# A change to a kernel

A Trainium2 kernel in raw Bass. Each change is traced through the code before it is run; then its result is given, and at the end why.

## The inputs

From the reference program:

~~~python
D_MODEL = 1024
BATCH = 1
SEQ = 512
DEPTH = 1
MIX_WIDTH = D_MODEL
ATTN_WIDTH = D_MODEL // 2
GDN_WIDTH = MIX_WIDTH - ATTN_WIDTH
DIFF_HEAD_DIM = 128
DIFF_QK_DIM = DIFF_HEAD_DIM // 2
DIFF_HEADS = ATTN_WIDTH // DIFF_HEAD_DIM
ATTN_BLOCK = 128
GDN_HEAD_DIM = 128
GDN_HEADS = GDN_WIDTH // GDN_HEAD_DIM
CONV_WIDTH = 4
GDN_CHUNK = 64
IN_COLS = 3 * ATTN_WIDTH + 4 * GDN_WIDTH + 2 * GDN_HEADS
N_KEYS = 128
N_EXPERTS = N_KEYS * N_KEYS
PEER_HEADS = 8
PEER_TOPK = 16
PEER_KEY_DIM = 256
PEER_HALF = PEER_KEY_DIM // 2
PEER_BLOCK = 128
MOD_CHUNKS = 6
NORM_EPS = 1e-6
NEG_INF = -1e30
kernel_name = "hymba_diffattn_gdn_peer_layer"
_drawn_inputs = setup_inputs
def setup_inputs(seed: int = 0) -> dict:
    key = jax.random.key(seed)
    ks = jax.random.split(key, 24)
    D = D_MODEL
    def nrm(k, shape, scale):
        return jax.random.normal(k, shape, jnp.float32) * scale
    dt = jnp.exp(jax.random.uniform(ks[10], (DEPTH, GDN_HEADS), jnp.float32,
                                    minval=math.log(1e-3), maxval=math.log(1e-1)))
    return {
        "x": nrm(ks[0], (BATCH, SEQ, D), 1.0),
        "c": nrm(ks[1], (BATCH, D), 1.0),
        "w_mod": nrm(ks[2], (DEPTH, D, MOD_CHUNKS * D), 0.5 * D ** -0.5),
        "b_mod": nrm(ks[3], (DEPTH, MOD_CHUNKS * D), 0.01),
        "pre_mix_gain": 1.0 + nrm(ks[4], (DEPTH, D), 0.02),
        "post_mix_gain": 1.0 + nrm(ks[5], (DEPTH, D), 0.02),
        "pre_ffn_gain": 1.0 + nrm(ks[6], (DEPTH, D), 0.02),
        "post_ffn_gain": 1.0 + nrm(ks[7], (DEPTH, D), 0.02),
        "w_in": nrm(ks[8], (DEPTH, D, IN_COLS), D ** -0.5),
        "conv_w": nrm(ks[9], (DEPTH, CONV_WIDTH, 3 * GDN_WIDTH), CONV_WIDTH ** -0.5),
        "a_log": jnp.log(jax.random.uniform(ks[11], (DEPTH, GDN_HEADS), jnp.float32,
                                             minval=1.0, maxval=16.0)),
        "dt_bias": dt + jnp.log(-jnp.expm1(-dt)),
        "lambda_q1": nrm(ks[12], (DEPTH, DIFF_QK_DIM), 0.1),
        "lambda_k1": nrm(ks[13], (DEPTH, DIFF_QK_DIM), 0.1),
        "lambda_q2": nrm(ks[14], (DEPTH, DIFF_QK_DIM), 0.1),
        "lambda_k2": nrm(ks[15], (DEPTH, DIFF_QK_DIM), 0.1),
        "attn_norm_gain": 1.0 + nrm(ks[16], (DEPTH, DIFF_HEAD_DIM), 0.02),
        "gdn_norm_gain": 1.0 + nrm(ks[17], (DEPTH, GDN_HEAD_DIM), 0.02),
        "w_out": nrm(ks[18], (DEPTH, MIX_WIDTH, D), MIX_WIDTH ** -0.5),
        "w_query": nrm(ks[19], (DEPTH, D, PEER_HEADS * PEER_KEY_DIM), D ** -0.5),
        "sub_keys": nrm(ks[20], (DEPTH, PEER_HEADS, 2, N_KEYS, PEER_HALF), PEER_HALF ** -0.5),
        "expert_down": nrm(ks[21], (DEPTH, N_EXPERTS, D), D ** -0.5),
        "expert_up": nrm(ks[22], (DEPTH, N_EXPERTS, D), D ** -0.5),
    }
def setup_inputs(seed=0):
    import zlib
    import numpy as np
    out = dict(_drawn_inputs(seed))
    spreads = {}
    factors = {'post_ffn_gain': 8.0, 'lambda_q2': 4.591, 'gdn_norm_gain': 3.018}
    for name, (base, spread) in spreads.items():
        noise = np.random.default_rng([zlib.crc32(name.encode()), seed]).standard_normal(out[name].shape)
        drawn = base * np.exp(spread * noise) if base else spread * noise
        out[name] = __import__('jax').numpy.asarray(drawn.astype(out[name].dtype))
    for name, factor in factors.items():
        out[name] = (out[name] * factor).astype(out[name].dtype)
    return out
~~~

## The kernel

This version passes the check below. Parts that the changes do not touch are left out, as marked.

~~~python
import math
from contextlib import ExitStack
import concourse.bass as bass
from concourse import mybir
F32 = mybir.dt.float32
F32R = mybir.dt.float32r
BF16 = mybir.dt.bfloat16
I32 = mybir.dt.int32
U32 = mybir.dt.uint32
ALU = mybir.AluOpType
ACT = mybir.ActivationFunctionType
AX_X = mybir.AxisListType.X
P = 128
D = 1024
SEQ = 512
KD = D // P
NB = SEQ // P
H = 4
HD = 128
QK = 64
CH = 64
NCH = SEQ // CH
# ... lines 23 to 28 left out
N_TILES = 128
T_VA, T_Z, T_KQ, T_GDN, T_OUT, T_QUERY = 0, 4, 8, 16, 28, 36
SLOT0 = T_KQ + 2
N_MOD = 48
T_DOWN = 52
T_UP = T_DOWN + N_TILES
T_ALL = T_UP + N_TILES
# ... lines 36 to 42 left out
ROWS = 8
PICKS = PH * TOPK
# ... lines 45 to 50 stand in the diff
def mod_order(m):
    half, r = divmod(m, 24)
    return (3 * half + r % 2, r // 2) if r < 16 else (3 * half + 2, r - 16)
def build(nc, x, c, mod_tiles, mod_bias_col, gain_cols, in_tiles,
          ba_w, conv_col, a_log, dt_bias, lambdas, head_gain_cols, out_tiles, query_tiles, keys_t,
          expert_tiles, out):
    act_dram = nc.dram_tensor("act_scratch", (N_TILES, P, SEQ), F32).ap()
    gate_flat = nc.dram_tensor("gate_scratch", (CELLS + NG * P * PICKS,), F32).ap()
    gate_dram = gate_flat[0:CELLS].rearrange("(n p t) -> n p t", n=N_TILES, p=P)
    x1_dram = nc.dram_tensor("x1_scratch", (NB, P, D), F32).ap()
    with ExitStack() as ctx:
        def sem(name):
            return ctx.enter_context(nc.semaphore(name))
        cursor = [17408]
        def at(name, shape, dt, offset=None):
            size = 2 if dt == BF16 else 4
            for n in shape[1:]:
                size *= n
            offset = cursor[0] if offset is None else offset
            cursor[0] = offset + (size + 31) // 32 * 32
            assert cursor[0] <= 229344, (name, cursor[0])
            return nc.alloc_sbuf_tensor_at(name, shape, dt, offset=offset)
# ... lines 73 to 75 left out
        gaincol = at("gaincol", [P, 4, KD], F32)
        modbcol = at("modbcol", [P, 6, KD], F32)
# ... lines 78 to 80 left out
        gate_m_at = cursor[0]
        gate_m = at("gate_m", [P, D], F32)
        gate_f = at("gate_f", [P, D], F32)
        raw = at("raw", [P, RAW, D], F32)
        whi = at("whi", [P, SPLIT, D], F32R)
        wlo = at("wlo", [P, SPLIT, D], F32R)
        acts = cursor[0]
        act_hi = at("act_hi", [P, KD, SEQ], F32R)
        act_lo = at("act_lo", [P, KD, SEQ], F32R)
        phase = cursor[0]
        xn = at("xn", [P, NB, D], F32)
        kbeg = at("kbeg", [P, NB, 512], F32, phase)
        kdec = at("kdec", [P, NB, 512], F32)
        modx = at("modx", [P, 4, D], F32, phase)
        l2r = at("l2r", [P, 8, SEQ], F32, phase)
        modr = at("modr", [P, 8, D], F32)
        cursor[0] -= 4 * D * 4
        onat = at("onat", [P, NB, D], F32, cursor[0] - 4 * D * 4)
        xs2 = at("xs2", [P, NB, D], F32, cursor[0] - 4 * D * 4)
        kq = cursor[0]
# ... lines 101 to 108 stand in the diff
        Tm = at("Tm", [P, NB, 512], F32)
        TT = at("TT", [P, NB, 512], F32)
        PM = at("PM", [P, NB, 512], F32)
        after_t = cursor[0]
        bias = at("bias", [P, 2, 512], F32, t_base)
# ... lines 114 to 117 left out
        wk = at("wk", [P, 4, 512], F32, t_base + 2 * 512 * 4)
        vbeta = at("vbeta", [P, NB, 512], F32, after_t)
        c_row = at("c_row", [P, D], F32, after_t + D * 4)
# ... lines 121 to 123 left out
        ones = at("ones", [P, P], F32, cursor[0] - 512 * 4)
        mrow = at("mrow", [P, 576], F32, cursor[0] + 3 * P * 4)
        gsm = at("gsm", [P, 288], F32)
        baw = at("baw", [P, KD, 8], F32)
        modcol = at("modcol", [P, 6, KD], F32)
        gcol = at("gcol", [P, 2, KD], F32)
        baT = at("baT", [8, SEQ], F32, kq + 2 * H * SEQ * 4 - SEQ * 4)
# ... lines 131 to 137 left out
        egT = at("egT", [P, NB, 512], F32, cursor[0] - NB * 512 * 4)
        gB = at("gB", [P, 16, P], F32, cursor[0] - NB * 512 * 4)
# ... lines 140 to 169 left out
        bank = [ctx.enter_context(nc.psum_tensor(f"bank{i}", [P, 512], F32)) for i in range(8)]
        cursor[0] = phase
        S = at("S", [P, NB, 2 * PH, P], F32)
# ... lines 173 to 178 stand in the diff
        wlo4 = at("wlo4", [P, WSLOT, D], F32R)
        late = cursor[0]
        aout = at("aout", [P, 2, SEQ], F32)
# ... lines 182 to 199 left out
        cursor[0] = phase
# ... lines 201 to 209 left out
        assert cursor[0] <= phase + 32 * 1024
        rows = at("rows", [P, ROWS, D], F32, phase + 32 * 1024)
        x1 = at("x1", [P, NB, D], F32, late)
        yo = at("yo", [P, NB, D], F32)
        ysp = at("ysp", [P, D], F32)
# ... lines 215 to 224 left out
        s_modl = [sem(f"mod_then_act_landed{i}") for i in range(4)]
        s_modl += [sem(f"mod_then_gates_landed{i}") for i in range(4)]
        s_modu = sem("mod_used")
        s_pool = sem("pool_consts")
        s_xij = sem("masks_made")
        s_cc = sem("c_silu")
# ... lines 231 to 247 left out
        s_gcol = sem("gate_columns")
        s_gsp = sem("gate_rows")
        s_gate = sem("gate_rows_copied")
# ... lines 251 to 266 left out
        s_av = sem("attn_values")
        s_oa = sem("attn_out_copied")
# ... lines 269 to 289 left out
        s_uw = sem("gdn_uw")
# ... lines 291 to 323 left out
        s_gexp = sem("topk_exp")
        s_zm = sem("zeros_made")
# ... lines 326 to 333 stand in the diff
        s_x1l = sem("x1_landed")
        s_idx = sem("sparse_picks_ready")
# ... lines 336 to 341 left out
        s_ygf = sem("expert_output_gated")
        s_ym = sem("y_mean_square")
# ... lines 344 to 349 stand in the diff
        @block.sync
        def _(sp):
            dq = sp.dma_start
            dq(c_row[:], c.partition_broadcast(P)).then_inc(s_crow, 16)
            for b in range(NB):
                dq(xn[:, b, :], x[b]).then_inc(s_x, 16)
            for dst, src in [(gaincol[:], gain_cols), (modbcol[:], mod_bias_col), (baw[:], ba_w)]:
                dq(dst, src).then_inc(s_c, 16)
            def load_mod(m):
                if m == 16:
# ... lines 360 to 369 stand in the diff
                    sp.wait_ge(s_lo, n - RAW + 1)
                dq(raw[:, n % RAW, :], src).then_inc(s_raw[n % RAW], 16)
            for m in range(16):
                load_mod(m)
                if m in (7, 9, 11, 13):
                    load_raw((m - 7) // 2, in_tiles[(m - 7) // 2])
            for dst, src in [(mrow[:, 0:48], conv_col),
# ... lines 377 to 379 left out
                             (lam_in, lambdas.partition_broadcast(P))]:
# ... lines 381 to 387 stand in the diff
            gate_cells = gate_flat[0:CELLS].rearrange("(p q) -> p q", p=P)
# ... lines 389 to 396 stand in the diff
            for n in range(4):
                load_raw(T_QUERY + n, query_tiles[n])
            for b in range(NB):
                sp.wait_ge(s_x1[b], 1)
                dq(x1_dram[b], xn[:, b, :]).then_inc(s_x1o, 16)
            sp.wait_ge(s_hlo, 2 * KD)
            sp.wait_ge(s_x1o, 16 * NB)
# ... lines 404 to 408 left out
            def down_tiles(t0, count):
                with sp.Fori(0, count // 4) as i:
                    for j in range(4):
                        t = i * 4 + (t0 + j)
                        sp.wait_ge(s_act, t + 1)
                        dq(act_dram[t], aout[:, j % 2, :]).then_inc(s_ast[j % 2], 16)
                        sp.wait_ge(s_lo, t + (T_DOWN + AHEAD - RAW + 1))
                        slot = (T_DOWN + AHEAD + j) % RAW
                        dq(raw[:, slot, :], expert_tiles[t + AHEAD]).then_inc(s_raw[slot], 16)
# ... lines 418 to 424 stand in the diff
            for r in range(2):
                sp.wait_ge(s_ast[r], 16 * 4)
            for r in range(RAW):
                gates_in(r, r)
            down_tiles(N_TILES - 4, 4)
            for r in range(2):
                sp.wait_ge(s_ast[r], 16 * (N_TILES // 2))
            def up_tile(t, j, raw_more, gates_more):
                slot = (T_UP + AHEAD + j) % RAW
                if raw_more:
                    sp.wait_ge(s_lo, t + (T_UP + AHEAD - RAW + 1))
                    dq(raw[:, slot, :], expert_tiles[t + (N_TILES + AHEAD)]).then_inc(s_raw[slot], 16)
                if gates_more:
                    sp.wait_ge(s_cf, t + RAW)
                    gates_in(t + 2 * RAW - 1, (j + RAW - 1) % RAW)
            for r in range(RAW - 1):
                sp.wait_ge(s_cf, r + 1)
                gates_in(r + RAW, r)
            with sp.Fori(0, N_TILES // 4 - 2) as i:
# ... lines 444 to 447 left out
            for t in range(N_TILES - 8, N_TILES):
                up_tile(t, t % 4, t + AHEAD < N_TILES, t + 2 * RAW - 1 < N_TILES)
            for b in FINISH:
                sp.wait_ge(s_yo[b], 1)
                dq(out[b], yo[:, b, :]).then_inc(s_out, 16)
            sp.wait_ge(s_out, 16 * NB)
        @block.gpsimd
        def _(pool):
# ... lines 456 to 459 left out
            g.iota(xij[:, 0, :], pattern=[[0, P]], base=0, channel_multiplier=1)
            g.iota(xij[:, 1, :], pattern=[[1, P]], base=0, channel_multiplier=0)
            g.iota(rel[:], pattern=[[-1, 512]], base=384, channel_multiplier=1,
                   allow_small_or_imprecise_dtypes=True)
            g.iota(iota16[:], pattern=[[1, TOPK]], base=0, channel_multiplier=0,
                   allow_small_or_imprecise_dtypes=True)
            g.iota(iotaN[:], pattern=[[1, P]], base=0, channel_multiplier=0,
                   allow_small_or_imprecise_dtypes=True)
            g.iota(tokcol, pattern=[[P, NB]], base=0, channel_multiplier=1,
                   allow_small_or_imprecise_dtypes=True)
            g.drain()
            g.affine_select(out=ident[:], in_=ident[:], compare_op=ALU.not_equal, fill=1.0, base=0,
# ... lines 472 to 510 left out
            pool.wait_ge(s_uw, NB)
# ... lines 512 to 525 left out
            for b in (0, 2):
                pool.wait_ge(s_yg, b // 2 + 1)
                g.tensor_tensor(xn[:, b, :], xn[:, b, :], xs2[:, b, :], ALU.add).then_inc(s_x1[b], 1)
# ... lines 529 to 536 left out
            pool.wait_ge(s_zst, 16 * TD * P // (NB * SEQ))
# ... lines 538 to 566 left out
            for r in range(2):
                pool.wait_ge(s_ast[r], 16 * (N_TILES // 2))
# ... lines 569 to 573 left out
            for b in (0, 2):
                pool.wait_ge(s_ygf, b // 2 + 1)
                g.tensor_tensor(yo[:, b, :], yo[:, b, :], x1[:, b, :], ALU.add).then_inc(s_yo[b], 1)
        @block.scalar
        def _(act):
            sc = nc.scalar
            def hi(n):
                raw_wait(act, n)
                if n >= T_DOWN:
                    sc.copy(whi4[:, n % WSLOT, :], raw[:, n % RAW, :]).then_inc(s_hi, 1)
                    return
                if n >= SPLIT:
# ... lines 586 to 592 stand in the diff
                              ACT.Square, accum_out=ssq[:, b:b + 1]).then_inc(s_ssq, 1)
                act.wait_ge(s_ssq, b + 1)
# ... lines 595 to 601 left out
            sc.copy(baw_hi[:], baw[:]).then_inc(s_bas, 1)
            act.wait_ge(s_xij, 1)
            def shifted(half, buf):
                for k in range(KD + 1):
                    if k < KD and (half == 0 or k % 2 == 0):
# ... lines 607 to 610 left out
                        sc.activation(buf[:, k % 4, :], bank[4 + k % 4 if half else 6 + k % 2][:], ACT.Identity,
                                      bias=bcol[:, half, k:k + 1],
                                      scale=acol[:, half, k:k + 1]).then_inc(s_hf, 1)
                    if k >= 1:
# ... lines 615 to 620 left out
                        sc.copy(act_hi[:, k - 1, :], buf[:, (k - 1) % 4, :]).then_inc(s_hhi, 1)
# ... lines 622 to 627 left out
            for b in range(NB):
                sc.copy(va[:, b, :], bank[b][:]).then_inc(s_nat, 1)
# ... lines 630 to 632 left out
            for b in range(NB):
                sc.activation(zs[:, b, :], bank[4 + b][:], ACT.Silu).then_inc(s_nat, 1)
            def kq_copy(n):
                act.wait_ge(s_used, n + 1)
                h = (n - T_KQ) // 2
                dst, scale = (qaT, QK ** -0.5) if (n - T_KQ) % 2 else (kaT, 1.0)
                sc.mul(dst[:, h, :], bank[n % 2][:], scale).then_inc(s_kq, 1)
# ... lines 640 to 646 left out
            sc.activation(g16(G_BETA), g16(G_BETA), ACT.Exp, scale=-1.0)
            sc.activation(g16(G_SP), g16(G_AY), ACT.Exp, scale=-1.0)
# ... lines 649 to 659 left out
            def copy_t(i):
                act.wait_ge(s_pt, i + 1)
                if i >= 2:
                    act.wait_ge(s_av, i - 1)
                n = (i % NB + 1) * P
                sc.copy(pT[:, i % 2, 0:n], bank[6][:, 0:n]).then_inc(s_ptc, 1)
            for s in range(T_OUT - SLOT0):
# ... lines 667 to 673 left out
                if s in (10, 14):
                    g = (s - 10) // 4
                    act.wait_ge(s_conv, 4 * g + 4)
# ... lines 677 to 683 stand in the diff
            for n in range(8):
                act.wait_ge(s_l2, n + 1)
                sc.activation(l2r[:, L2_ORDER[n], :], bank[SUM_BANK[n]][:], ACT.Ln,
                              bias=eps_t).then_inc(s_l2r, 1)
            for n in range(8):
                act.wait_ge(s_l2r, n + 1)
                r = l2r[:, L2_ORDER[n], :]
                sc.activation(r, r, ACT.Exp, scale=-0.5).then_inc(s_l2e, 1)
            for t in range(NB):
                act.wait_ge(s_du[t % 2], t // 2 + 1)
                sc.activation(LM[:, t, :], LM[:, t, :], ACT.Exp, scale=-1.0).then_inc(s_de, 1)
# ... lines 695 to 702 left out
            for t in range(NB):
                act.wait_ge(s_LT, t + 1)
                sc.copy(LT[:, t, :], bank[t][:]).then_inc(s_LTc, 1)
            act.wait_ge(s_conv, 12)
            sc.activation(qkvT[:, 8:12, :], qkvT[:, 8:12, :], ACT.Silu).then_inc(s_silu, 1)
            for k in range(1, 6):
                for t in range(NB):
# ... lines 710 to 713 left out
                    sc.copy(PM[:, t, :], bank[t % 2][:]).then_inc(s_pc, 1)
                    if 2 <= n < 4 * NB + 2:
                        m = n - 2
                        act.wait_ge(s_tr, m + 1)
                        sc.copy(TT[:, m % NB, :], bank[4 + m % 2][:]).then_inc(s_tc, 1)
            for t in range(NB):
                act.wait_ge(s_uw, t + 1)
                if t == 0:
                    act.wait_ge(s_qg, 1)
                sc.copy(u[:, t, :], bank[2 * (t % 2)][:])
                sc.copy(wT[:, t, :], bank[2 * (t % 2) + 1][:]).then_inc(s_uwc, 1)
# ... lines 725 to 731 stand in the diff
                    last = sc.activation(TT[:, b, (g % H) * HD:(g % H + 1) * HD],
                                         onat[:, b, g * HD:(g + 1) * HD], ACT.Square,
                                         accum_out=o_ms[:, 8 * b + g:8 * b + g + 1])
                return last
            gate_copy(0)
# ... lines 737 to 740 left out
            for c in range(NCH):
                t = c // 2
# ... lines 743 to 750 stand in the diff
                if c == 1:
                    act.wait_ge(s_ams, 1)
# ... lines 753 to 758 left out
            for k in range(KD):
# ... lines 760 to 763 left out
                sc.activation(act_hi[:, k, :], bank[6 + k % 2][:], ACT.Identity, scale=g).then_inc(s_ohi, 1)
# ... lines 765 to 784 left out
            def x1_square(b):
                act.wait_ge(s_x1[b], 1)
                sc.activation(osq[:, b * D:(b + 1) * D], xn[:, b, :], ACT.Square,
# ... lines 788 to 805 left out
            for n in range(16):
# ... lines 807 to 809 left out
                sc.copy(qTs[:, n % 2, :], bank[n % 4][:]).then_inc(s_qT, 1)
                hi(T_QUERY + n + 2)
            def hi_of_down(i, j, t0):
                n = T_DOWN + 3 + t0 + j
                act.wait_ge(s_raw[n % RAW], i * 16 + 16 * (n // RAW + 1))
                sc.copy(whi4[:, n % WSLOT, :], raw[:, n % RAW, :]).then_inc(s_hi, 1)
# ... lines 816 to 820 left out
            def down_tiles(t0, count):
                with act.Fori(0, count // 4) as i:
                    for j in range(4):
                        hi_of_down(i, j, t0)
                        gelu_of(i, j, t0)
# ... lines 826 to 833 left out
            at_tile = 4
            for b in range(NB):
# ... lines 836 to 842 stand in the diff
            for j in range(4):
                hi_of_down(0, j, N_TILES - 4)
                gelu_of(0, j, N_TILES - 4)
                if j >= 1:
                    round_coef(j - 1, j - 1)
            def up_ahead(t, i, j, more):
                if more:
# ... lines 850 to 853 left out
                    sc.copy(whi4[:, n % WSLOT, :], raw[:, n % RAW, :]).then_inc(s_hi, 1)
            with act.Fori(0, N_TILES // 4 - 1) as i:
                for j in range(4):
                    up_ahead(i * 4 + j, i, j, True)
            up_ahead(N_TILES - 4, N_TILES // 4 - 1, 0, True)
# ... lines 859 to 879 left out
        def _(pe):
            mm = nc.tensor.matmul
            def split_wait(n):
                pe.wait_ge(s_lo, n + 1)
            def column_tile(slot, out_bank, h_low=None, whi=whi, wlo=wlo):
                for k in range(KD):
# ... lines 886 to 888 left out
                    mm(out_bank[:], whi[:, slot, w], act_hi[:, k, :], start=(k == 0), stop=False)
# ... lines 890 to 964 left out
            def values(i):
# ... lines 966 to 972 left out
                last.then_inc(s_av, 1)
# ... lines 974 to 1001 left out
            def blk(t):
                return slice(t * P, (t + 1) * P)
# ... lines 1004 to 1008 left out
            mm(bank[7][:, 0:16], masks[:, M_U, :], g16(G_LOG), start=True, stop=True).then_inc(s_gc, 1)
# ... lines 1010 to 1065 left out
            def level_t(n):
# ... lines 1067 to 1081 left out
                for h in range(H):
                    if k < 4:
                        last = mm(bank[2 + t % 2][:, hs(h)], TT[:, t, hs(h)], PM[:, t, hs(h)],
                                  start=True, stop=True)
                    else:
                        last = mm(bank[4 + t % 2][:, hs(h)], PM[:, t, hs(h)], TT[:, t, hs(h)],
# ... lines 1088 to 1108 left out
            for t in range(NB):
# ... lines 1110 to 1115 left out
                for h in range(H):
                    mm(bank[2 * (t % 2)][:, hs(h)], TT[:, t, hs(h)], vbeta[:, t, hs(h)], start=True, stop=True)
                for h in range(H):
                    last = mm(bank[2 * (t % 2) + 1][:, hs(h)], kbeg[:, t, hs(h)], TT[:, t, hs(h)],
                              start=True, stop=True)
# ... lines 1121 to 1127 stand in the diff
            gate_row(0)
            pe.wait_ge(s_uwc, NB)
            for c in range(NCH):
# ... lines 1131 to 1134 left out
                for h in range(H):
                    off = h * HD + CH * (c % 2)
                    last = mm(bank[0][r, hs(h)], wT[:, t, off:off + CH], state[:, hs(h)], start=True, stop=True)
# ... lines 1138 to 1142 left out
                for h in range(H):
                    mm(bank[2 + c % 2][r, hs(h)], qkvT[:, h, tok], state[:, hs(h)], start=(h == 0),
                       stop=False, skip_group_check=True)
                pe.wait_ge(s_vn, c + 1)
                if c < NCH - 1:
                    for h in range(H):
                        last = mm(bank[1][:, hs(h)], kdec[r, t, hs(h)], vnew[r, hs(h)], start=True, stop=True)
                    last.then_inc(s_kv, 1)
                for h in range(H):
                    off = h * HD + CH * (c % 2)
# ... lines 1153 to 1162 stand in the diff
                if k == 4:
                    pe.wait_ge(s_on, NB)
                if k >= 2:
                    pe.wait_ge(s_olo, k - 1)
                for b in range(NB):
                    last = nc.tensor.transpose(bank[6 + k % 2][:, blk(b)], onat[:, b, blk(k)], ident[:])
# ... lines 1169 to 1184 left out
            for k in range(KD):
# ... lines 1186 to 1190 left out
                for b in range(NB):
                    last = nc.tensor.transpose(bank[4 + k % 4][:, blk(b)], xs2[:, b, blk(k)], ident[:])
                last.then_inc(s_xT, 1)
            def key_scores(n):
# ... lines 1195 to 1199 left out
                for b in range(NB):
                    last = mm(bank[4 + n % 2][:, blk(b)], qTs[:, n % 2, blk(b)], keys[:, n, :],
# ... lines 1202 to 1211 left out
            def down_tile(i, j, free):
                t = i * 4 + j
                pe.wait_ge(s_lo, t + (T_DOWN + 1))
                if free:
                    pe.wait_ge(s_act, t - 3)
                column_tile(j, bank[DOWN_BANK[j]], None, whi4, wlo4)
            for j in range(4):
# ... lines 1219 to 1227 stand in the diff
                for b in range(NG):
                    a = blk(b)
                    if start and b == 2:
                        pe.wait_ge(s_act, N_TILES)
                    for half in range(2):
                        w = slice(half * 512, (half + 1) * 512)
                        o = bank[2 * b + half][:]
                        mm(o, chi[:, j % WSLOT, a], whi4[:, j % WSLOT, w], start=start, stop=False,
                           skip_group_check=True)
                        mm(o, chi[:, j % WSLOT, a], wlo4[:, j % WSLOT, w], start=False, stop=False,
                           skip_group_check=True)
                        last = mm(o, clo[:, j % WSLOT, a], whi4[:, j % WSLOT, w], start=False, stop=stop,
# ... lines 1240 to 1245 left out
            with pe.Fori(1, N_TILES // 4 - 1) as i:
                for j in range(4):
                    up_tile(i * 4 + j, j, False, False)
            for t in range(N_TILES - 4, N_TILES):
                up_tile(t, t % 4, False, t == N_TILES - 1)
        @block.vector
        def _(dve):
# ... lines 1253 to 1273 left out
            tt(masks[:, M_U, :], masks[:, M_U, :], ident[:], ALU.add)
# ... lines 1275 to 1285 left out
            ts(negm[:], rel[:], 0.0, NEG, ALU.is_lt, ALU.mult).then_inc(s_xij, 1)
            def mod_tile(m):
# ... lines 1288 to 1300 stand in the diff
                w = slice(k0, k1)
                tt(bcol[:, half, w], modcol[:, 3 * half, w], modbcol[:, 3 * half, w], ALU.add)
                tt(acol[:, half, w], modcol[:, 3 * half + 1, w], modbcol[:, 3 * half + 1, w], ALU.add)
# ... lines 1304 to 1316 stand in the diff
                   ALU.subtract).then_inc(s_hlo, 1)
            dve.wait_ge(s_c, 16 * 3)
            for r in range(4):
                for m in range(4 * r, 4 * r + 4):
                    mod_tile(m)
                    if m == 1:
                        dve.wait_ge(s_ssq, NB)
                        ts(rstd, ssq, 1.0 / D, EPS, ALU.mult, ALU.add).then_inc(s_msq, 1)
# ... lines 1325 to 1327 left out
                mod_columns(0, 2 * r, 2 * r + 2)
                if r >= 1:
                    low(0, 2 * r - 2, wk)
                    low(0, 2 * r - 1, wk)
            low(0, KD - 2, wk)
# ... lines 1333 to 1340 stand in the diff
                ps = bank[n % 2]
                ts(o, ps[:], conv_w[:, n, 3:4], None, ALU.mult)
                for j in (2, 1, 0):
                    s = 3 - j
                    v.drain()
                    last = stt(out=o[:, s:], in0=ps[:, 0:SEQ - s], scalar=conv_w[:, n, j:j + 1],
                               in1=o[:, s:], op0=ALU.mult, op1=ALU.add)
# ... lines 1348 to 1352 left out
            v.drain()
            v.tensor_reduce(lam[:, 0:2], l64[:, 0:2, :], AX_X, ALU.add).then_inc(s_lam, 1)
# ... lines 1355 to 1362 stand in the diff
            ts(lam[:, 2:3], lam[:, 2:3], LAMBDA_INIT, -1.0, ALU.add, ALU.mult)
            dve.wait_ge(s_ba, 1)
# ... lines 1365 to 1368 left out
            tt(th(g16(G_Y)), ba[:, :, 4:8], dt4.unsqueeze(1).to_broadcast([P, NB, H]), ALU.add)
# ... lines 1370 to 1373 left out
            ts(g16(G_BETA), g16(G_BETA), 1.0, None, ALU.add)
            stt(out=g16(G_SP), in0=g16(G_Y), scalar=0.0, in1=g16(G_SP), op0=ALU.max, op1=ALU.add)
# ... lines 1376 to 1379 left out
            def biased(i):
                h, b = divmod(i, NB)
                n = (b + 1) * P
                if b == 0:
                    stt(out=bias[:, h % 2, :], in0=rel[:], scalar=-(2.0 ** (-8.0 * (h + 1) / H)),
                        in1=negm[:], op0=ALU.mult, op1=ALU.add)
# ... lines 1386 to 1389 left out
                for m in range(2):
                    v.tensor_tensor_reduce(out=pr[:, i % 2, m, 0:n], in0=bank[2 + 2 * (i % 2) + m][:, 0:n],
                                           in1=bias[:, h % 2, 512 - n:512], scale=1.0, scalar=-3e38,
                                           op0=ALU.add, op1=ALU.max, accum_out=asm[:, i % 2, m:m + 1])
                v.drain()
                ts(asm[:, i % 2, 2:4], asm[:, i % 2, 0:2], -1.0, None, ALU.mult).then_inc(s_mx, 1)
            def difference(i):
# ... lines 1397 to 1404 left out
                stt(out=pr[:, i % 2, 0, 0:n], in0=pr[:, i % 2, 1, 0:n], scalar=a[:, 1:2],
                    in1=pr[:, i % 2, 0, 0:n], op0=ALU.mult, op1=ALU.add).then_inc(s_pd, 1)
            def attn_out(i):
                h, b = divmod(i, NB)
                dve.wait_ge(s_av, i + 1)
# ... lines 1410 to 1414 left out
            for s in range(T_OUT - SLOT0):
# ... lines 1416 to 1423 left out
                if T_GDN <= SLOT0 + s < T_OUT:
# ... lines 1425 to 1435 stand in the diff
            v.drain()
# ... lines 1437 to 1509 left out
            def mean_squares(t):
                dve.wait_ge(s_osq, t + 1)
                rows = o_ms[:, 8 * t + 4:8 * t + 8]
                ts(rows, rows, 1.0 / HD, EPS, ALU.mult, ALU.add).then_inc(s_oms, 1)
# ... lines 1514 to 1517 left out
            def normed_heads(t):
# ... lines 1519 to 1521 left out
                v.reciprocal(rows, rows)
# ... lines 1523 to 1528 stand in the diff
                r = slice(CH * (c % 2), CH * (c % 2) + CH)
                dve.wait_ge(s_wS, c + 1)
                tt(vnew[r, :], u[r, t, :], bank[0][r, :], ALU.subtract).then_inc(s_vn, 1)
                if c == 1:
                    dve.wait_ge(s_asq, 1)
                    ts(heads(0), heads(0), 1.0 / HD, EPS, ALU.mult, ALU.add).then_inc(s_ams, 1)
# ... lines 1535 to 1539 left out
                if c < NCH - 1:
                    dve.wait_ge(s_car, c + 1)
                    dve.wait_ge(s_kv, c + 1)
                    tt(state[:], carried, bank[1][:], ALU.add).then_inc(s_st, 1)
                if c >= 2 and c % 2 == 0:
                    gated_heads(t - 1)
                if c >= 3 and c % 2 == 1:
                    normed_heads(t - 1)
# ... lines 1548 to 1557 stand in the diff
                v.drain()
                ts(rstd[:, b:b + 1], rstd[:, b:b + 1], 1.0 / D, EPS, ALU.mult, ALU.add).then_inc(s_ym, 1)
# ... lines 1560 to 1563 left out
            def y_gated(b):
                for half in range(2):
                    w = slice(half * 512, (half + 1) * 512)
                    last = stt(out=xs2[:, b, w], in0=bank[4 * half + b][:], scalar=rstd[:, b:b + 1],
                               in1=gate_m[:, w], op0=ALU.mult, op1=ALU.mult)
                if b % 2 == 0:
                    last.then_inc(s_yg, 1)
            def x1_added(b):
                v.drain()
                tt(xn[:, b, :], xn[:, b, :], xs2[:, b, :], ALU.add).then_inc(s_x1[b], 1)
            def x1_mean(pair):
                dve.wait_ge(s_ssq, NB + 2 + 2 * pair)
                w = slice(2 * pair, 2 * pair + 2)
                ts(rx[:, w], ssq[:, w], 1.0 / D, EPS, ALU.mult, ALU.add).then_inc(s_msq, 1)
# ... lines 1578 to 1610 left out
            for k in range(0, KD, 2):
# ... lines 1612 to 1614 left out
                ts(hfl2[:, (k + 1) % 4, :], bank[4 + (k + 1) % 4][:], acol[:, 1, k + 1:k + 2], bcol[:, 1, k + 1:k + 2],
                   ALU.mult, ALU.add).then_inc(s_hfo, 1)
# ... lines 1617 to 1624 left out
            def splits(count):
                for _ in range(count):
                    n = split[0]
                    dve.wait_ge(s_hi, n + 1)
                    tt(wlo4[:, n % WSLOT, :], raw[:, n % RAW, :], whi4[:, n % WSLOT, :].bitcast(F32),
                       ALU.subtract).then_inc(s_lo, 1)
                    split[0] += 1
# ... lines 1632 to 1693 left out
            def retrieve(b):
# ... lines 1695 to 1698 left out
                for h in range(PH):
                    tt(cand[:, h, :].rearrange("p (a c) -> p a c", a=TOPK),
                       top[:, 2 * h, :].unsqueeze(2).to_broadcast([P, TOPK, TOPK]),
                       top[:, 2 * h + 1, :].unsqueeze(1).to_broadcast([P, TOPK, TOPK]), ALU.add)
                splits(1)
# ... lines 1704 to 1713 left out
                for m, (op, arg) in enumerate([(ALU.logical_shift_right, 4), (ALU.bitwise_and, 15)]):
# ... lines 1715 to 1720 left out
                    splits(1)
# ... lines 1722 to 1724 left out
                    splits(1)
                    v.drain()
                    v.tensor_reduce(pick[:, m, :], flat, AX_X, ALU.add)
                v.drain()
                stt(out=esp[:], in0=pick[:, 0, :], scalar=float(P), in1=pick[:, 1, :],
                    op0=ALU.mult, op1=ALU.add)
                splits(1)
                dve.wait_ge(s_gexp, b + 1)
                g3 = pick[:, 2, :].rearrange("p (h k) -> p h k", h=PH)
                v.tensor_reduce(gsum[:, PH:2 * PH], g3, AX_X, ALU.add)
# ... lines 1735 to 1738 left out
                splits(1)
                v.drain()
# ... lines 1741 to 1746 stand in the diff
            for b in range(NB):
                retrieve(b)
            splits(T_UP - split[0])
            def coef_of(t):
                j = t % RAW
                dve.wait_ge(s_ain[j], AIN0 + 16 * (t // RAW + 1))
                dve.wait_ge(s_gin[j], GIN0 + 16 * (t // RAW + 1))
# ... lines 1754 to 1758 left out
            def add_row(k):
# ... lines 1760 to 1769 left out
                else:
                    stt(out=ysp[:], in0=rows[:, k % ROWS, :], scalar=c, in1=ysp[:], op0=ALU.mult,
                        op1=ALU.add).then_inc(s_axpy, 1)
# ... lines 1773 to 1775 left out
            for t in range(3):
                splits(1)
                clo_of(t)
            added = 0
            for t in range(N_TILES - 3):
# ... lines 1781 to 1784 left out
                splits(1)
                if t + 4 < N_TILES:
# ... lines 1787 to 1791 left out
            def out_mean(n):
# ... lines 1793 to 1796 left out
                ts(rstd[:, b:b + 1], rstd[:, b:b + 1], 1.0 / D, EPS, ALU.mult, ALU.add).then_inc(s_ym, 1)
# ... lines 1798 to 1808 left out
            def out_added(n):
                b = FINISH[n]
                v.drain()
                tt(yo[:, b, :], yo[:, b, :], x1[:, b, :], ALU.add).then_inc(s_yo[b], 1)
# ... lines 1813 to 1875 left out
~~~

## The check

Each version is built for the chip and then run in the instruction-level simulator with its race detector on. The run must end, and the outputs must be finite and agree with the reference within bounds. A version can fail by a data race, a semaphore race, a deadlock, NaN or inf, wrong values, a read of memory that it has not written, or a refusal by the build. The simulator fills memory that was never written with NaN and refuses most reads of bytes that still belong to an earlier tile.

## Change 1, to the kernel above

~~~diff
--- before.py
+++ after.py
@@ -45,6 +45,8 @@
 APICK = 8
 MGROUP = 32
 DOWN_BANK = (6, 7, 4, 5)
+GATE_TILE = 116
+GATE_BANK = (6, 0)
 CELLS = N_TILES * P * TD
 SGROUP = 8
 FINISH = (3, 0, 1, 2)
@@ -101,8 +103,10 @@
         kaT = at("kaT", [P, H, SEQ], F32)
         qaT = at("qaT", [P, H, SEQ], F32)
         osq = at("osq", [P, NB * D], F32, kq)
+        va_at = cursor[0]
         va = at("va", [P, NB, 512], F32)
         zs = at("zs", [P, NB, 512], F32)
+        k_at = cursor[0] + 4 * SEQ * 4
         qkvT = at("qkvT", [P, 12, SEQ], F32)
         u = at("u", [P, NB, 512], F32, cursor[0] - 4 * SEQ * 4)
         t_base = cursor[0]
@@ -173,6 +177,10 @@
         keys = at("keys", [P, 2 * PH, P], F32)
         qTs = at("qTs", [P, 2, SEQ], F32)
         hfl2 = at("hfl2", [P, 4, SEQ], F32)
+        modz = [at(f"modz{i}", [P, D], F32, base + 4096 * (i % 2))
+                for i, base in enumerate(b for b in (va_at, k_at, t_base, t_base + 4 * SEQ * 4 * 2)
+                                         for _ in range(2))]
+        modf = at("modf", [P, 8, D], F32, phase + 32 * 1024)
         zeros = at("zeros", [P, NB * SEQ], F32, kq)
         cursor[0] = phase + 64 * 1024
         whi4 = at("whi4", [P, WSLOT, D], F32R)
@@ -326,8 +334,8 @@
         s_zst = sem("gate_cells_zeroed")
         s_mrg = sem("merged_gates_ready")
         s_sct = [sem(f"gate_groups_scattered{i}") for i in range(2)]
-        s_ain, AIN0 = s_modl[0:4], 16 * 10
-        s_gin, GIN0 = s_modl[4:8], 16 * 2
+        s_ain, AIN0 = s_modl[0:4], 16 * 7
+        s_gin, GIN0 = s_modl[4:8], 16 * 5
         s_cf = sem("coef_ready")
         s_chi = sem("coef_hi")
         s_clo = sem("coef_lo")
@@ -344,6 +352,13 @@
         s_yr = sem("y_root")
         s_yo = [sem(f"out_ready{b}") for b in range(NB)]
         s_out = sem("out_stored")
+        def mod_slot(m):
+            if m < 16:
+                return modr[:, m % 8, :], s_modl[m % 8], 16 * (m // 8 + 1)
+            if m < 24:
+                return modx[:, m % 4, :], s_modl[m % 4], 16 * (m // 4 - 1)
+            count = (m - 24) // 8 + (5 if m % 8 < 4 else 3)
+            return (modz[m % 8][:] if m < 40 else modf[:, m % 8, :]), s_modl[m % 8], 16 * count
         def raw_wait(eng, n):
             eng.wait_ge(s_raw[n % RAW], 16 * (n // RAW + 1))
         block = ctx.enter_context(nc.Block())
@@ -360,10 +375,15 @@
                     sp.wait_ge(s_xT, KD)
                 if 8 <= m < 16:
                     sp.wait_ge(s_modu, m - 7)
-                if m >= 20:
+                if 20 <= m < 24:
                     sp.wait_ge(s_modu, m - 3)
-                dst, landed = (modr[:, m % 8, :], s_modl[m % 8]) if m < 16 else \
-                    (modx[:, m % 4, :], s_modl[m % 4])
+                if m == 24:
+                    sp.wait_ge(s_av, H * NB)
+                if 26 <= m < 40:
+                    sp.wait_ge(s_uw, NB)
+                if 32 <= m < 40:
+                    sp.wait_ge(s_modu, m - 7)
+                dst, landed, _ = mod_slot(m)
                 dq(dst, mod_tiles[m]).then_inc(landed, 16)
             def load_raw(n, src):
                 if n >= RAW:
@@ -381,7 +401,7 @@
                 dq(dst, src).then_inc(s_hc, 16)
             for n in range(4, T_OUT):
                 load_raw(n, in_tiles[n])
-                for m in range(2 * n + 8, min(2 * n + 10, N_MOD)):
+                for m in range(2 * n + 8, min(2 * n + 10, 24)):
                     load_mod(m)
             for n in range(4):
                 load_raw(T_OUT + n, out_tiles[n])
@@ -389,8 +409,12 @@
             sp.wait_ge(s_zm, 1)
             for q in range(TD * P // (NB * SEQ)):
                 dq(gate_cells[:, q * NB * SEQ:(q + 1) * NB * SEQ], zeros[:]).then_inc(s_zst, 16)
+            for m in range(24, 32):
+                load_mod(m)
             for n in range(4, 8):
                 load_raw(T_OUT + n, out_tiles[n])
+                for m in range(2 * n + 24, 2 * n + 26):
+                    load_mod(m)
             sp.wait_ge(s_on, NB)
             for b in range(NB):
                 dq(xn[:, b, :], x[b]).then_inc(s_xr, 16)
@@ -418,7 +442,10 @@
             def gates_in(t, j):
                 dq(a_in[:, j, :], act_dram[t, :, 0:TD]).then_inc(s_ain[j], 16)
                 dq(g_in[:, j, :], gate_dram[t]).then_inc(s_gin[j], 16)
-            down_tiles(0, N_TILES - 4)
+            down_tiles(0, 8)
+            for m in range(40, N_MOD):
+                load_mod(m)
+            down_tiles(8, N_TILES - 12)
             sp.wait_ge(s_idx, 1)
             for r in range(2):
                 sp.wait_ge(s_sct[r], 8 * PICKS * NG)
@@ -586,7 +613,7 @@
                     act.wait_ge(s_used, n - SPLIT + 1)
                 sc.copy(whi[:, n % SPLIT, :], raw[:, n % RAW, :]).then_inc(s_hi, 1)
             act.wait_ge(s_crow, 16)
-            sc.activation(c_row[:], c_row[:], ACT.Silu).then_inc(s_cc, 1)
+            sc.activation(gate_f[:], c_row[:], ACT.Silu).then_inc(s_cc, 1)
             act.wait_ge(s_x, 16 * NB)
             for b in range(NB):
                 sc.activation(qkvT[:, 0:2, :], xn[:, b, :].rearrange("p (a n) -> p a n", a=2),
@@ -677,7 +704,7 @@
                     sc.activation(qkvT[:, 4 * g:4 * g + 4, :], qkvT[:, 4 * g:4 * g + 4, :],
                                   ACT.Silu).then_inc(s_silu, 1)
                     if g == 0:
-                        act.wait_ge(s_modu, N_MOD)
+                        act.wait_ge(s_modu, 24)
                     act.wait_ge(s_silu, g + 1)
                     for n in range(4 * g, 4 * g + 4):
                         sc.activation(l2r[:, n, :], qkvT[:, n, :], ACT.Square).then_inc(s_sq, 1)
@@ -725,7 +752,8 @@
             def gate_copy(g):
                 act.wait_ge(s_gsp, g + 1)
                 for half in range(2):
-                    last = sc.copy((gate_m, gate_f)[g][:, half * 512:(half + 1) * 512], bank[6 + half][:])
+                    last = sc.copy((gate_m, gate_f)[g][:, half * 512:(half + 1) * 512],
+                                   bank[GATE_BANK[g] + half][:])
                 last.then_inc(s_gate, 1)
             def head_squares(b, g0):
                 for g in range(g0, g0 + H):
@@ -743,8 +771,6 @@
                 r = slice(CH * (c % 2), CH * (c % 2) + CH)
                 act.wait_ge(s_qkv, c + 1)
                 sc.copy(onat[r, t, 512:1024], bank[2 + c % 2][r, :]).then_inc(s_oc, 1)
-                if c == 0:
-                    gate_copy(1)
                 if c % 2:
                     act.wait_ge(s_oc, c + 1)
                     head_squares(t, H).then_inc(s_osq, 1)
@@ -836,7 +862,9 @@
                 down_tiles(at_tile, BEST[b] - 1 - at_tile)
                 at_tile = BEST[b] - 1
                 picked_exp(b)
-            down_tiles(at_tile, N_TILES - 4 - at_tile)
+            down_tiles(at_tile, GATE_TILE - at_tile)
+            gate_copy(1)
+            down_tiles(GATE_TILE, N_TILES - 4 - GATE_TILE)
             def round_coef(t, j):
                 act.wait_ge(s_cf, t + 1)
                 sc.copy(chi[:, j % WSLOT, :], coef[:, j % WSLOT, :]).then_inc(s_chi, 1)
@@ -1121,7 +1149,7 @@
                 last.then_inc(s_uw, 1)
             def gate_row(g):
                 for k in range(KD):
-                    last = mm(bank[6 + k // 4][:, blk(k % 4)],
+                    last = mm(bank[GATE_BANK[g] + k // 4][:, blk(k % 4)],
                               gcol[:, g, k:k + 1].to_broadcast([P, P]), ident[:], start=True, stop=True)
                 last.then_inc(s_gsp, 1)
             pe.wait_ge(s_gcol, 1)
@@ -1153,10 +1181,7 @@
                     last = mm(bank[2 + c % 2][r, hs(h)], QKT[r, t, off:off + CH], vnew[r, hs(h)],
                               start=False, stop=True, skip_group_check=True)
                 last.then_inc(s_qkv, 1)
-                if c == 0:
-                    pe.wait_ge(s_gate, 1)
-                    gate_row(1)
-            pe.wait_ge(s_gate, 2)
+            pe.wait_ge(s_gate, 1)
             def head_transposes(k):
                 if k == 0:
                     pe.wait_ge(s_ona, NB)
@@ -1219,9 +1244,15 @@
                 if DOWN_BANK[j] == 4:
                     pe.wait_ge(s_S, 16)
                 down_tile(0, j, False)
-            with pe.Fori(1, N_TILES // 4) as i:
+            with pe.Fori(1, GATE_TILE // 4 - 1) as i:
                 for j in range(4):
                     down_tile(i, j, True)
+            pe.wait_ge(s_gcol, 2)
+            gate_row(1)
+            with pe.Fori(GATE_TILE // 4 - 1, N_TILES // 4) as i:
+                for j in range(4):
+                    down_tile(i, j, True)
+            pe.wait_ge(s_gate, 2)
             def up_tile(t, j, start, stop):
                 pe.wait_ge(s_lo, t + (T_UP + 1))
                 pe.wait_ge(s_clo, t + 1)
@@ -1288,13 +1319,9 @@
                 if m == 0:
                     dve.wait_ge(s_cc, 1)
                 part, k = mod_order(m)
-                if m < 16:
-                    t = modr[:, m % 8, :]
-                    dve.wait_ge(s_modl[m % 8], 16 * (m // 8 + 1))
-                else:
-                    t = modx[:, m % 4, :]
-                    dve.wait_ge(s_modl[m % 4], 16 * (m // 4 - 1))
-                v.tensor_tensor_reduce(out=t, in0=t, in1=c_row[:], scale=1.0, scalar=0.0, op0=ALU.mult,
+                t, landed, count = mod_slot(m)
+                dve.wait_ge(landed, count)
+                v.tensor_tensor_reduce(out=t, in0=t, in1=gate_f[:], scale=1.0, scalar=0.0, op0=ALU.mult,
                                        op1=ALU.add, accum_out=modcol[:, part, k:k + 1]).then_inc(s_modu, 1)
             def mod_columns(half, k0, k1):
                 v.drain()
@@ -1304,13 +1331,11 @@
                 v.drain()
                 stt(out=acol[:, half, w], in0=acol[:, half, w], scalar=1.0, in1=gaincol[:, half, w],
                     op0=ALU.add, op1=ALU.mult).then_inc(s_cols, 1)
-            def gate_columns():
-                v.drain()
-                gates = modcol[:].rearrange("p (a c) k -> p a c k", a=2)[:, :, 2, :]
-                biases = modbcol[:].rearrange("p (a c) k -> p a c k", a=2)[:, :, 2, :]
-                tt(gcol[:], gates, biases, ALU.add)
-                v.drain()
-                tt(gcol[:], gcol[:], gaincol[:, 2:4, :], ALU.mult).then_inc(s_gcol, 1)
+            def gate_columns(g):
+                v.drain()
+                tt(gcol[:, g, :], modcol[:, 3 * g + 2, :], modbcol[:, 3 * g + 2, :], ALU.add)
+                v.drain()
+                tt(gcol[:, g, :], gcol[:, g, :], gaincol[:, 2 + g, :], ALU.mult).then_inc(s_gcol, 1)
             def low(half, k, buf):
                 dve.wait_ge(s_hhi, KD * half + k + 1)
                 tt(act_lo[:, k, :], buf[:, k % 4, :], act_hi[:, k, :].bitcast(F32),
@@ -1333,8 +1358,9 @@
             low(0, KD - 1, wk)
             dve.wait_ge(s_bas, 1)
             tt(baw_lo[:], baw[:], baw_hi[:].bitcast(F32), ALU.subtract).then_inc(s_bas, 1)
-            for m in range(16, 28):
+            for m in range(16, 24):
                 mod_tile(m)
+            gate_columns(0)
             def conv(n):
                 dve.wait_ge(s_used, T_GDN + n + 1)
                 o = qkvT[:, n, :]
@@ -1355,8 +1381,6 @@
             ts(hgain[:, 0:1], hgain[:, 0:1], 1.0 - LAMBDA_INIT, None, ALU.mult)
             dve.wait_ge(s_baT, 1)
             v.tensor_copy(baT[:], bank[2][0:8, :]).then_inc(s_bac, 1)
-            for m in range(28, 36):
-                mod_tile(m)
             dve.wait_ge(s_lame, 1)
             tt(lam[:, 2:3], lam[:, 0:1], lam[:, 1:2], ALU.subtract)
             v.drain()
@@ -1425,11 +1449,6 @@
                     conv(SLOT0 + s - T_GDN)
                 if s < H * NB:
                     difference(s)
-                for m in range(2 * s + 36, min(2 * s + 38, N_MOD)):
-                    mod_tile(m)
-                if s == 6:
-                    mod_columns(1, 0, KD)
-                    gate_columns()
             dve.wait_ge(s_gc, 1)
             v.tensor_copy(g16(G_CUM), bank[7][:, 0:16]).then_inc(s_gcc, 1)
             v.memset(state[:], 0.0).then_inc(s_st, 1)
@@ -1523,6 +1542,8 @@
                 v.drain()
                 tt(by_head(o), by_head(o), rows.unsqueeze(2).to_broadcast([P, H, P]),
                    ALU.mult).then_inc(s_on, 1)
+            for m in range(24, 26):
+                mod_tile(m)
             dve.wait_ge(s_uwc, NB)
             for c in range(NCH):
                 t = c // 2
@@ -1548,10 +1569,15 @@
             mean_squares(NB - 1)
             gated_heads(NB - 1)
             normed_heads(NB - 1)
+            for m in range(26, 30):
+                mod_tile(m)
             for k in range(KD):
                 dve.wait_ge(s_ohi, k + 1)
                 stt(out=act_lo[:, k, :], in0=bank[6 + k % 2][:], scalar=hgain[:, k // 4:k // 4 + 1],
                     in1=act_hi[:, k, :].bitcast(F32), op0=ALU.mult, op1=ALU.subtract).then_inc(s_olo, 1)
+            for m in range(30, 40):
+                mod_tile(m)
+            mod_columns(1, 0, KD)
             def block_mean(b):
                 dve.wait_ge(s_yq, b + 1)
                 tt(rstd[:, b:b + 1], ssq2[:, 2 * b:2 * b + 1], ssq2[:, 2 * b + 1:2 * b + 2], ALU.add)
@@ -1741,6 +1767,11 @@
                 if b < NG:
                     merge(b)
                 else:
+                    for m in range(40, N_MOD):
+                        mod_tile(m)
+                        if m % 3 == 0:
+                            splits(1)
+                    gate_columns(1)
                     sparse_picks()
             dve.wait_ge(s_lo, T_DOWN + 2)
             v.drain()
~~~

### Trace

1. Hunks in order.
 - Constants `GATE_TILE = 116` and `GATE_BANK = (6, 0)`.
 - `va_at` and `k_at` name two offsets.
 - `modz` (eight 4 KiB slots) and `modf` (32 KiB) are new.
 - `AIN0` and `GIN0` become 16*7 and 16*5.
 - `mod_slot` gives buffer, semaphore and count.
 - SP: new waits in `load_mod`; tiles 24 to 39 load around the out tiles, 40 to 47 after 8 down tiles.
 - ACT: silu(c) goes to `gate_f`; `l2r` waits `s_modu` 24; `gate_copy(1)` moves to tile 116.
 - PE: `gate_row(1)` moves between tiles 111 and 112, on banks 0 and 1.
 - DVE: mod tiles move later; `gate_columns` is split by gate.

2. Offsets from `phase`. `l2r` takes 16 KiB and `modr` 32 KiB; the cursor then goes back 16 KiB, so `kq` = 32K. `kaT` is 32-40K, `qaT` 40-48K, `va` 48-56K, `zs` 56-64K, `qkvT` 64-88K with `u` in 80-88K, `Tm` 88-96K, `TT` 96-104K, `PM` 104-112K. `modz` 0,1 cover `va`; 2,3 cover 72-80K, exactly `qkvT[:, 4:8]`; 4,5 cover `Tm`; 6,7 cover `PM`. Q, V's reused bytes `u`, `zs` and `TT` are untouched. `modf` is 32-64K. The cursor is reset to phase+64K before `whi4`, so later placements do not move.

3. Do the semaphore counts agree? Slots 0 to 3 receive m=0,8,16,20,24,32,40: for m=24, 0+5=5; m=32, 6; m=40, 7. Slots 4 to 7 receive 4,12,28,36,44: for 28, 3; 36, 4; 44, 5. The totals 7 and 5 equal the new `AIN0` and `GIN0`. m=20 gives 16*(5-1)=64, also right.

4. Can a later load fill an earlier count? Load 24 follows `s_av` 16, reached after DVE's attention work, which follows mod tiles 16 to 23 in its program. Load 32 waits `s_modu` 25, load 39 waits 32, so each predecessor in the slot is consumed. Load 40 follows `s_act` 8; those tiles need DVE splits issued after mod tile 39. `gates_in` follows `s_idx`, after tile 47. No overlap of increments remains.

5. Are the `modz` bytes dead at load? `va` is read by `values(i)`, whose last matmul increments `s_av`; 16 covers all. K, `Tm` and `PM` wait for `s_uw` 4. PE starts and completes matmuls in order, per the Trainium skill's TensorE page, so all earlier transposes and level matmuls have finished; the chunk loop reads `qkvT[:, h, tok]` for h 0 to 3 only. The homes of `wT`, `QKT`, `LM` and `LT` stand in left-out lines; no printed line puts them in these ranges.

6. Who overwrites `modz` before mod tile 39 is read? `hfl2` (44-52K), `whi4` (64-80K), `wlo4` (80-96K) and `x1` (96-112K) all follow the x1 and hidden-state work, whose DVE part comes after `mod_columns(1, 0, KD)`. ACT's `head_squares` writes `TT`, outside. The scratch of the y squares is in left-out lines and is the one ACT write that could coincide with tiles 30 to 39; nothing printed shows a clash.

7. Can SP and DVE block each other? `load_raw(T_OUT+4)` comes after loads 24 to 31; of these, loads 26 to 31 need only `s_uw`. DVE takes 24 and 25, giving `s_modu` 26, enough for loads 32 and 33. Loads 34 to 37 need 27 to 30, given by tiles 26 to 29, placed before the `act_lo` loop. Then `load_raw(T_OUT+7)` is issued, and loads 38 and 39 need 31 and 32, given by tiles 30 and 31, already loaded. If out tiles need PE to free split slots, `s_olo` is complete before tile 30. The low split of out tiles lies in unseen lines; printed DVE code has none between `olo` and `block_mean`.

8. Silu storage. `c_row` is at `after_t`+4 KiB, inside `vbeta`, which GDN fills; the new late reads use `gate_f` instead. ACT writes it before `s_cc`; DVE waits `s_cc` at m=0. The next printed write is `gate_copy(1)`, behind `s_gsp` 2, `s_gcol` 2 and therefore tile 47. An alias starting at `gate_m_at` may exist in unseen lines; its size cannot be judged. Readers of the final `gate_f` come after the up phase.

9. `modf` against `keys` (32-40K), `qTs` (40-44K), `hfl2` (44-52K). `s_act` 8 implies PE did down tiles, after key scores read keys and `qTs`, and after `act_lo` was made from `hfl2`. `rows` shares the 32 KiB, but its gathers use picks produced by `sparse_picks()`, after tile 47. Closed.

10. `gate_row(1)`. The first Fori runs i=1 to 27, tiles 4 to 111; the second i=28 to 31, tiles 112 to 127. Down tiles use banks 6,7,4,5, so banks 0 and 1 are free; their last `qT` readers on ACT precede its down work. ACT handles 112 to 115, then copies banks 0 and 1. `pe.wait_ge(s_gate, 2)` stands before `up_tile` starts bank 0. Each blk has start=True and no accumulation, so the bank-wide clearing of written bits does no harm. The old banks 6,7 reuse keeps `s_gate` 1.

11. Deadlock at tile 112? PE waits for DVE's `gate_columns(1)`. ACT with 111 done has issued hi for tile 115, so DVE can make the splits up to down tile 115 before needing more. Its count up to there is retrieve's splits plus the two at m=42 and 45; the retrieve total and `BEST` are unseen. SP's loads 40 to 47 were issued near tile 8, so DVE never waits on the stalled tail. `down_tiles(8, 116)` has 29 trips, ends at tile 123, and keeps slots aligned since 8%4=0.

12. Columns. Tiles 16 to 23 give part 2, complete before `gate_columns(0)`; 24 to 39 give parts 3 and 4, complete before `mod_columns(1)`; 40 to 47 give part 5. Drains stand before each reader. `s_cols` keeps its total of 5. `l2r` overlays `modx`, last read at tile 23, so `s_modu` 24 is right.

13. `modcol` and `gcol` now live into retrieval. They lie at phase+120K or above, where `yo` and `ysp` are written only in the up phase. Whether a retrieval buffer reaches there is in left-out lines.

14. Counts, orders and printed overlaps all close. The riskiest new access is the late part-5 write and `gcol` read at tile 112; `pe.wait_ge(s_gcol, 2)` orders it, and only unseen placement could break it. The forecast is a pass, with residual risk in hidden aliases and the split count.

Verdict before the run: it passes the check (chance of passing: 68 in 100).

### Result

The version passed the check. It also gave the right result on a Trainium2 chip.

## Why change 1 passed

A near version failed with a data race:

~~~text
RaceCondition: Single-core race (core 0)
WRITE(modz0_113) without proper synchronization with prior op READ(va_75) which is PE instruction #841, but this WRITE is only synchronized with PE instructions through #780. The current op is SDMA packets on HWDGE queue of SP (qSPDynamicHW) engines 0,1,2,3,4,5,6,7,8,9,10,11,12,13,14,15 (#93 on engine 0).
Prior Instruction I-5145 :  PE Matmult wait:S[attn_out_copied]>=15 out=[dt.float32@bank7_set:[[512, 128], [1, 128]]] in=[dt.float32@va_75_set+384:[[2048, 128], [1, 128]], dt.float32@pT_84_set+512:[[1024, 128], [1, 128]]] start_tensor_calc=True stop_tensor_calc=False tile_size=(128, 128) tile_position=(0, 0) 
[cut]
~~~

From that version to this one:

~~~diff
--- before.py
+++ after.py
@@ -378,4 +378,6 @@
                 if 20 <= m < 24:
                     sp.wait_ge(s_modu, m - 3)
+                if m == 24:
+                    sp.wait_ge(s_av, H * NB)
                 if 26 <= m < 40:
                     sp.wait_ge(s_uw, NB)
~~~

The easiest place to break is the load of tile 24. `modz[0]` and `modz[1]` start at `va_at` and fill the 8 KiB of `va`. PE still reads `va` in `values(i)` up to the sixteenth attention item. `last.then_inc(s_av, 1)` counts those items, so `sp.wait_ge(s_av, H * NB)` waits for all 16. Tile 25 is issued after it by the same SP program.

The near version differs only in lacking that wait at `m == 24`. Its message names the pair: the DMA write of `modz0_113` against PE instruction #841, which reads `va_75_set+384`. SP was ordered only through PE #780. The read carries `attn_out_copied` >= 15 and uses the second `pT` slot, which fits the last item, i = 15. Neither the raw-slot waits nor `s_zm` had covered that matmul.

The deciding rule comes from the code and the message: a DMA may overwrite bytes that a compute instruction of another engine reads only after a wait that covers their last reader. The other `modz` slots lie over K, `Tm` and `PM` and have `sp.wait_ge(s_uw, NB)`. Reuse of a slot has `s_modu` at `m - 7`. `modf` is loaded after `s_act` 8, when `keys`, `qTs` and `hfl2` have been consumed.

The trace in hindsight. The forecast was right. Step 5 decided it: it tied `va` to `s_av` 16 and K, `Tm` and `PM` to `s_uw` 4, and the near run shows that the first tie is needed. Step 14 ranked the `gcol` write and the read at tile 112 as riskier, where the near run exposes `va`. Steps 5, 6, 7, 8, 11 and 13 rest partly on left-out lines: the homes of `wT` and `LM`, the y-square scratch, the out-tile splits, aliases of `gate_f`, the retrieval split count and retrieval buffers. The pass settles these for the checker, and the chip gave the right result as well.

To carry over. When DMA loads are moved into buffers laid over older tensors, find for each slot the last reader of the old bytes and the wait on the issuing queue that covers its final increment; a wait that guards the neighbouring slots may not cover this one.
